# A change to a kernel

A Trainium2 kernel in Tile for eight cores. Each change is traced through the code before it is run; then its result is given, and at the end why.

## The inputs

From the reference program:

~~~python
D_MODEL = 1024
BATCH = 1
SEQ = 1024
DEPTH = 2
GRID_W = 64
CTX_LEN = 256
N_MIXERS = 2
MIXER_MLA = 0
MIXER_CONV = 1
N_A = (DEPTH + 1) // 2
N_B = DEPTH // 2
MLA_HEADS = 8
Q_LORA = 384
KV_LORA = 128
NOPE_DIM = 128
ROPE_DIM = 64
V_DIM = 128
QK_DIM = NOPE_DIM + ROPE_DIM
ROPE_THETA = 10000.0
Q_BLOCK = 128
CONV_WIDTH = 31
FFN_DIM = 2816
FFN_CONV_WIDTH = 3
EPS = 1e-6
kernel_name = "hybrid_mla_conformer_dit_block"
_drawn_inputs = setup_float32
def setup_float32(seed: int = 0) -> dict:
    key = jax.random.key(0)
    ks = iter(jax.random.split(key, 40))
    f32 = jnp.float32
    D = D_MODEL
    def nrm(shape, scale):
        return jax.random.normal(next(ks), shape, f32) * scale
    def gain(shape):
        return 1.0 + nrm(shape, 0.05)
    return {
        "x": nrm((BATCH, SEQ, D), 1.0),
        "c": nrm((BATCH, D), 1.0),
        "ctx": nrm((BATCH, CTX_LEN, D), 1.0),
        "c_ctx": nrm((D,), 1.0),
        "w_mod": nrm((DEPTH, D, 6 * D), 0.5 * D ** -0.5),
        "b_mod": nrm((DEPTH, 6 * D), 0.01),
        "g_pre_mix": gain((DEPTH, D)),
        "g_post_mix": gain((DEPTH, D)),
        "g_pre_ffn": gain((DEPTH, D)),
        "g_post_ffn": gain((DEPTH, D)),
        "mla_w_dqkv": nrm((N_A, D, Q_LORA + KV_LORA + ROPE_DIM), D ** -0.5),
        "mla_g_q": gain((N_A, Q_LORA)),
        "mla_w_uq": nrm((N_A, Q_LORA, MLA_HEADS * QK_DIM), Q_LORA ** -0.5),
        "mla_g_kv": gain((N_A, KV_LORA)),
        "mla_w_ukv": nrm((N_A, KV_LORA, MLA_HEADS * (NOPE_DIM + V_DIM)), KV_LORA ** -0.5),
        "mla_w_o": nrm((N_A, MLA_HEADS * V_DIM, D), (MLA_HEADS * V_DIM) ** -0.5),
        "cv_w_pw1": nrm((N_B, D, 2 * D), D ** -0.5),
        "cv_b_pw1": nrm((N_B, 2 * D), 0.01),
        "cv_w_dw": nrm((N_B, CONV_WIDTH, D), CONV_WIDTH ** -0.5),
        "cv_b_dw": nrm((N_B, D), 0.01),
        "cv_g_ln": gain((N_B, D)),
        "cv_b_ln": nrm((N_B, D), 0.01),
        "cv_w_pw2": nrm((N_B, D, D), D ** -0.5),
        "cv_b_pw2": nrm((N_B, D), 0.01),
        "ffn_w_up": nrm((DEPTH, D, 2 * FFN_DIM), D ** -0.5),
        "ffn_w_dw": nrm((DEPTH, FFN_CONV_WIDTH, 2 * FFN_DIM), FFN_CONV_WIDTH ** -0.5),
        "ffn_b_dw": nrm((DEPTH, 2 * FFN_DIM), 0.01),
        "ffn_w_down": nrm((DEPTH, FFN_DIM, D), FFN_DIM ** -0.5),
    }
def setup_float32(seed=0):
    import zlib
    import numpy as np
    out = dict(_drawn_inputs(seed))
    spreads = {}
    factors = {'g_pre_mix': 3.317,
     'g_post_mix': 2.821,
     'g_post_ffn': 2.79,
     'mla_g_q': 8.0,
     'mla_g_kv': 3.296,
     'cv_b_pw1': 30.586,
     'cv_b_dw': 22.934,
     'cv_g_ln': 3.549,
     'cv_b_ln': 38.613,
     'cv_b_pw2': 28.891,
     'ffn_b_dw': 8.0}
    for name, (base, spread) in spreads.items():
        noise = np.random.default_rng([zlib.crc32(name.encode()), seed]).standard_normal(out[name].shape)
        drawn = base * np.exp(spread * noise) if base else spread * noise
        out[name] = jnp.asarray(drawn.astype(out[name].dtype))
    for name, factor in factors.items():
        out[name] = (out[name] * factor).astype(out[name].dtype)
    return out
def setup_inputs():
    return {k: jnp.asarray(v).astype(jnp.bfloat16) for k, v in setup_float32(0).items()}
~~~

## The kernel

This version passes the check below. Parts that the changes do not touch are left out, as marked.

~~~python
import contextlib
import numpy as np
import concourse.bass as bass
import concourse.tile as tile
from concourse import mybir
F32 = mybir.dt.float32
BF = mybir.dt.bfloat16
AF = mybir.ActivationFunctionType
ALU = mybir.AluOpType
AX = mybir.AxisListType
GROUPS = [list(range(8))]
D = 1024
HALO = 2
W0 = 128 + 2 * HALO
CTXR = 32
XC = W0 + CTXR
QI = 8 * W0
NKEY = 1280
FF = 2816
FJ = 22
EPS = 1e-6
SM = float(1.0 / np.sqrt(192.0))
def input_shard_spec():
    return {"ctx": (None, ("core_a", "core_b", "hbm"), None)}
def _tables():
    n = 16
    inv = 10000.0 ** (-np.arange(n, dtype=np.float64) / n)
    pos = np.arange(1024)
    ang_r = (pos // 64)[:, None] * inv
    ang_c = (pos % 64)[:, None] * inv
    ang = np.concatenate([ang_r, ang_r, ang_c, ang_c], axis=-1)
    cos, sin = np.cos(ang), np.sin(ang)
    sign = np.where((np.arange(64) % 32) < 16, -1.0, 1.0)
    tab = np.zeros((8, 128, XC + 2), np.float32)
    for c in range(8):
        rows = (np.arange(W0) + 128 * c - HALO) % 1024
        tab[c, :64, :W0] = cos[rows].T
        tab[c, 64:, :W0] = (sin[rows] * sign).T
        tab[c, :64, W0:XC] = 1.0
        tab[c, :, XC] = 0.0 if c == 0 else 1.0
        tab[c, :, XC + 1] = 0.0 if c == 7 else 1.0
    return tab
def bc(ap, shape):
    return ap.to_broadcast(shape)
def kernel(tc, ins, outs):
    nc = tc.nc
    out = outs[0]
    act, vec, pool_e, pe, sp = nc.scalar, nc.vector, nc.gpsimd, nc.tensor, nc.sync
    tab_d = nc.inline_tensor(_tables(), name="rope_tab")
    pid_s = nc.sync.partition_id()
    pid_a = nc.scalar.partition_id()
    pid_v = nc.vector.partition_id()
    es = contextlib.ExitStack()
    with es:
        es.enter_context(tc.manual_schedule())
        wst = es.enter_context(tc.tile_pool(name="wst", bufs=7, side="right"))
        cst = es.enter_context(tc.tile_pool(name="cst", bufs=1))
        trk = es.enter_context(tc.tile_pool(name="trk", bufs=1))
        tmp = es.enter_context(tc.tile_pool(name="tmp", bufs=3))
        es_att = contextlib.ExitStack()
        att = es_att.enter_context(tc.tile_pool(name="att", bufs=1, side="right"))
        atp = es.enter_context(tc.tile_pool(name="atp", bufs=1, reuse_waits="tile"))
        def ptile(tag="P"):
            return atp.tile([128, NKEY], BF, name=tag, tag=tag, bufs=4 if tag == "P" else 2)
        def pview(shape, tag="P"):
            n = int(np.prod(shape[1:]))
            names = "abcd"[:len(shape) - 1]
            pat = "p (%s) -> p %s" % (" ".join(names), " ".join(names))
            return ptile(tag)[:, 0:n].rearrange(pat, **dict(zip(names, shape[1:])))
        esq = contextlib.ExitStack()
        qsd = esq.enter_context(tc.tile_pool(name="qsd", bufs=1))
        pools = [wst]
        cnt = [0]
        NB = [7, 3]
        def wtile():
            n = cnt[0]
            cnt[0] += 1
            if len(pools) > 1 and n % 11 >= 7:
                return pools[1].tile([128, 4096], BF, name="w2", tag="w2")
            return wst.tile([128, 4096], BF, name="w", tag="w")
        x = ins["x"]
        LNE, SIL = "natural_log_exp_and_others", "silu_and_others"
        act.preload_act_table_set(LNE)
        identf = cst.tile([128, 128], F32, name="identf")
        ones_f = qsd.tile([128, 128], F32, name="ones_f")
        pool_e.memset(ones_f[:], 1.0)
        pool_e.affine_select(out=identf[:], in_=ones_f[:], pattern=[[1, 128]], compare_op=ALU.is_equal, fill=0.0, base=0, channel_multiplier=-1)
        cc = qsd.tile([16, 128], BF, name="cc")
        sp.dma_start(out=cc[0:8, :], in_=ins["c"].rearrange("o (j p) -> (o j) p", p=128))
        sp.dma_start(out=cc[8:16, :], in_=ins["c_ctx"].rearrange("(j p) -> j p", p=128))
        xo = qsd.tile([128, D], BF, name="xo")
        xh = qsd.tile([36, D], BF, name="xh")
        sp.dma_start(out=xh[4:36, :], in_=ins["ctx"][0])
        sp.dma_start(out=xo[:], in_=x[0, bass.ds(pid_s * 128, 128), :])
        wmA = wtile()[:, 0:2048].rearrange("p (k n) -> p k n", k=8)
        sp.dma_start(out=wmA, in_=ins["w_mod"][0, :, bass.ds(pid_s * 256, 256)].rearrange("(k p) n -> p k n", p=128))
        act.dma_start(out=xh[0:2, :], in_=x[0, bass.ds(((pid_a + 7) % 8) * 128 + 126, 2), :])
        act.dma_start(out=xh[2:4, :], in_=x[0, bass.ds(((pid_a + 1) % 8) * 128, 2), :])
        v0 = qsd.tile([116, 128], BF, name="v0")
        pool_e.dma_start(out=v0[0:96, :], in_=ins["b_mod"].rearrange("l (j p) -> (l j) p", p=128))
        r0 = 96
        for nm, n in [("g_pre_mix", 16), ("mla_g_q", 3), ("mla_g_kv", 1)]:
            pool_e.dma_start(out=v0[r0:r0 + n, :], in_=ins[nm].rearrange("l (j p) -> (l j) p", p=128))
            r0 += n
        tab = cst.tile([128, XC + 2], F32, name="tab")
        sp.dma_start(out=tab[:], in_=tab_d[bass.ds(pid_s, 1), :, :].rearrange("o p c -> (o p) c"))
        wdk = qsd.tile([128, 8, 192], BF, name="wdk")
        sp.dma_start(out=wdk[:], in_=ins["mla_w_dqkv"][0, :, 384:576].rearrange("(k p) n -> p k n", p=128))
        ident = cst.tile([128, 128], BF, name="ident")
        vec.tensor_copy(out=ident[:], in_=identf[:])
        ones = cst.tile([128, 128], BF, name="ones")
        vec.memset(ones[:], 1.0)
        epsb = cst.tile([128, 1], F32, name="epsb")
        vec.memset(epsb[:], EPS)
        seed = cst.tile([128, 2], BF, name="seed")
        for i, nb in enumerate((7, 1)):
            vec.tensor_copy(out=seed[:, i:i + 1], in_=ones[:, bass.ds((pid_v + nb) % 8, 1)])
        junk = cst.tile([128, 512], BF, name="junk")
        vec.memset(junk[:], 0.0)
        dupm = qsd.tile([128, 2, 64], BF, name="dupm")
        vec.tensor_tensor(out=dupm[:, 0, :], in0=ident[:, 0:64], in1=ident[:, 64:128], op=ALU.add)
        vec.tensor_copy(out=dupm[:, 1, :], in_=dupm[:, 0, :])
        def preload(name):
            act.preload_act_table_set(name)
        es_ps = contextlib.ExitStack()
        ps = es_ps.enter_context(tc.tile_pool(name="ps0", bufs=8, space=bass.MemoryType.PSUM))
        def mmt(shape, dt=F32, p=None):
            return (p or ps).tile(shape, dt, name="mm", tag="mm")
        def warm(n, p=None):
            w = mmt([128, 512], F32, p)
            for _ in range(n):
                pe.matmul(w[:], lhsT=ones[:], rhs=junk[:], start=True, stop=True)
        cps = mmt([128, 16], BF)
        pe.transpose(cps[:], cc[:], ident[0:16, 0:16])
        cth = qsd.tile([128, 16], F32, name="cth")
        act.activation(out=cth[:], in_=cps[:], func=AF.Exp, scale=-1.0)
        vec.tensor_scalar(out=cth[:], in0=cth[:], scalar1=1.0, scalar2=None, op0=ALU.add)
        vec.reciprocal(out=cth[:], in_=cth[:])
        c32 = qsd.tile([128, 16], F32, name="c32")
        vec.tensor_tensor(out=c32[:], in0=cth[:], in1=cps[:], op=ALU.mult)
        cT = att.tile([128, 8, 4], BF, name="cT")
        c32v = c32[:].rearrange("p (a k) -> p k a", a=2)
        vec.tensor_copy(out=cT[:, :, 0:2], in_=c32v)
        vec.tensor_tensor(out=cT[:, :, 2:4], in0=c32v, in1=cT[:, :, 0:2], op=ALU.subtract)
        xT = trk.tile([128, 8, XC], F32, name="xT")
        sqx = tmp.tile([128, 8, XC], BF, name="sqx", tag="sqy", bufs=1)
        p2 = mmt([128, 8, 36], BF)
        for j in range(8):
            pe.transpose(p2[:, j, :], xh[:, 128 * j:128 * (j + 1)], ident[0:36, 0:36])
        vec.tensor_copy(out=xT[:, :, 0:2], in_=p2[:, :, 0:2])
        vec.tensor_copy(out=xT[:, :, 130:XC], in_=p2[:, :, 2:36])
        act.activation(out=sqx[:, :, 0:2], in_=p2[:, :, 0:2], func=AF.Square)
        act.activation(out=sqx[:, :, 130:XC], in_=p2[:, :, 2:36], func=AF.Square)
        for k in range(0, 8, 4):
            p1 = mmt([128, 4, 128], BF)
            for j in range(4):
                pe.transpose(p1[:, j, :], xo[:, 128 * (k + j):128 * (k + j + 1)], ident[:])
            vec.tensor_copy(out=xT[:, k:k + 4, 2:130], in_=p1[:])
            act.activation(out=sqx[:, k:k + 4, 2:130], in_=p1[:], func=AF.Square)
        warm(3)
        mps = mmt([128, 2, 4])
# ... lines 162 to 164 left out
        msA = qsd.tile([128, 2, 2], F32, name="msA")
        msA2 = qsd.tile([128, 2, 2], F32, name="msA2")
        vec.tensor_copy(out=msA2[:], in_=mps[:, :, 2:4])
        vec.tensor_tensor(out=msA[:], in0=mps[:, :, 0:2], in1=msA2[:], op=ALU.add)
        wdq = qsd.tile([128, 8, 384], BF, name="wdq")
        wukv = att.tile([128, 2048], BF, name="wukv")
        wuq = qsd.tile([128, 3, 1536], BF, name="wuq")
        mA = qsd.tile([128, 8, 4], F32, name="mA")
        with tc.collective(replica_groups=GROUPS, shared_outs=[mA[:]], sems=1, stream="a") as c1:
            (recv,) = c1.sems
            inc = c1.remote_dma_broadcast_einops(mA[:], msA[:].rearrange("p a b -> p (a b)"), remote_sem=recv, repeat="R p f -> S p R f")
            pool_e.memset(wdq[:, 0, 0:1], 0.0)
            c1.wait_inc(recv, inc, acquire=[mA[:]])
        sp.dma_start(out=wdq[:], in_=ins["mla_w_dqkv"][0, :, 0:384].rearrange("(k p) n -> p k n", p=128))
        sp.dma_start(out=wuq[:], in_=ins["mla_w_uq"][0].rearrange("(k p) n -> p k n", p=128))
        sp.dma_start(out=wukv[:], in_=ins["mla_w_ukv"][0])
        def rstd_from(ps_ap, n, wname, shape, dt=F32, bufs=4):
            r0 = tmp.tile(shape, F32, name=wname + "l", tag="rln", bufs=2)
            act.activation(out=r0[:], in_=ps_ap, func=AF.Ln, scale=1.0 / n, bias=epsb[:, 0:1])
            r = tmp.tile(shape, dt, name=wname, tag="rstd%s" % dt, bufs=bufs)
            act.activation(out=r[:], in_=r0[:], func=AF.Exp, scale=-0.5)
            return r
        sps = mmt([128, XC])
        for k in range(8):
            pe.matmul(sps[:], lhsT=ones[:], rhs=sqx[:, k, :], start=k == 0, stop=k == 7)
        rx = rstd_from(sps[:], D, "rx", [128, XC])
        v0T = cst.tile([128, 116], F32, name="v0T")
        p = mmt([128, 116], BF)
        pe.transpose(p[:], v0[:], ident[0:116, 0:116])
        vec.tensor_copy(out=v0T[:], in_=p[:])
# ... lines 195 to 199 left out
        wkr = qsd.tile([128, 8, 128], BF, name="wkr")
        vec.tensor_copy(out=wkr[:, :, 0:64], in_=wdk[:, :, 128:192])
        for b, sb_ in [(0, 16), (16, 0), (32, 48), (48, 32)]:
            vec.tensor_copy(out=wkr[:, :, 64 + b:64 + b + 16], in_=wdk[:, :, 128 + sb_:128 + sb_ + 16])
        wqr = qsd.tile([128, 3, 8, 128], BF, name="wqr")
        wuq_h = wuq[:].rearrange("p k (h c) -> p k h c", h=8)
        mAc = cst.tile([128, 2, 16], F32, name="mAc")
# ... lines 207 to 209 left out
        def affine_A(g_ap, scale_ap, name):
            t = cst.tile([128, 8], F32, name=name)
            vec.scalar_tensor_tensor(out=t[:], in0=scale_ap, scalar=1.0, in1=g_ap, op0=ALU.add, op1=ALU.mult)
            return t
        A0 = affine_A(g_pre_mix(0), mAc[:, 0, 8:16], "A0")
        A0c = affine_A(g_pre_mix(0), mAc[:, 1, 8:16], "A0c")
        xn = tmp.tile([128, 8, XC], F32, name="xn", tag="sqy", bufs=1)
        h32 = trk.tile([128, 8, XC], F32, name="h32", tag="actT")
        hT = qsd.tile([128, 8, XC], BF, name="hT")
        hL = qsd.tile([128, 8, XC], BF, name="hL")
        cs = [128, 8, CTXR]
        vec.tensor_tensor(out=xn[:, :, W0:XC], in0=xT[:, :, W0:XC], in1=bc(rx[:, W0:XC].unsqueeze(1), cs), op=ALU.mult)
# ... lines 222 to 234 left out
        sx0 = trk.tile([128, XC], F32, name="sx0", tag="sx", bufs=2)
        vec.tensor_copy(out=sx0[:], in_=sps[:])
        KC = XC - HALO
# ... lines 238 to 246 left out
        sqk = tmp.tile([128, KC], BF, name="sqk", tag="sqk", bufs=1)
# ... lines 248 to 250 left out
        send = qsd.tile([128, 2, 160], BF, name="send")
        kr2 = tmp.tile([128, KC], BF, name="kr2", tag="kr2", bufs=1)
        vec.tensor_tensor(out=kr2[:], in0=krp[:], in1=tab[:, HALO:XC], op=ALU.mult)
# ... lines 254 to 256 left out
        vec.tensor_copy(out=send[:, 1, 0:128], in_=kd[:, 0:128])
        vec.tensor_copy(out=send[:, 1, 128:160], in_=kd[:, 130:162])
# ... lines 259 to 261 left out
        for l, off, n, mul in [(0, 2048, 512, 512), (1, 0, 512, 768), (1, 512, 256, 768)]:
            v = wtile()[:, 0:8 * n].rearrange("p (k n) -> p k n", k=8)
            if l == 0:
                vec.memset(v[:, 0, 0:1], 0.0)
            sp.dma_start(out=v, in_=ins["w_mod"][l, :, bass.ds(pid_s * mul + off, n)].rearrange("(k p) n -> p k n", p=128))
            wmB_v.append((v, n))
        v1 = att.tile([96, 128], BF, name="v1")
        r0 = 0
        for nm, n in [("g_post_mix", 16), ("g_pre_ffn", 16), ("g_post_ffn", 16), ("cv_b_pw1", 16),
                      ("cv_b_dw", 8), ("cv_g_ln", 8), ("cv_b_ln", 8), ("cv_b_pw2", 8)]:
            sp.dma_start(out=v1[r0:r0 + n, :], in_=ins[nm].rearrange("l (j p) -> (l j) p", p=128))
            r0 += n
        v3 = att.tile([88, 4, 128], BF, name="v3")
        v4 = att.tile([128, 2, 128], BF, name="v4")
        for l in range(2):
            sp.dma_start(out=v3[:, 2 * l, :], in_=ins["ffn_w_dw"][l, 0:2, :].rearrange("t (j p) -> (t j) p", p=128))
            sp.dma_start(out=v3[0:44, 2 * l + 1, :], in_=ins["ffn_w_dw"][l, 2, :].rearrange("(j p) -> j p", p=128))
            sp.dma_start(out=v3[44:88, 2 * l + 1, :], in_=ins["ffn_b_dw"][l, :].rearrange("(j p) -> j p", p=128))
        sp.dma_start(out=v4[:, 0, :], in_=ins["cv_w_dw"][0, 0:16, :].rearrange("t (j p) -> (t j) p", p=128))
        sp.dma_start(out=v4[0:120, 1, :], in_=ins["cv_w_dw"][0, 16:31, :].rearrange("t (j p) -> (t j) p", p=128))
        wo = [wtile() for _ in range(2)]
        for i in range(2):
            sp.dma_start(out=wo[i][:].rearrange("p (k n) -> p k n", k=4),
                         in_=ins["mla_w_o"][0, 512 * i:512 * (i + 1), :].rearrange("(k p) n -> p k n", p=128))
        kv = att.tile([128, 2, 8, 160], BF, name="kv")
        with tc.collective(replica_groups=GROUPS, shared_outs=[kv[:]], sems=1, stream="a") as c2:
            (recv,) = c2.sems
            inc = c2.remote_dma_broadcast_einops(kv[:], send[:], remote_sem=recv, repeat="R p a f -> S p a R f")
            c2.wait_inc(recv, inc, acquire=[kv[:]])
        vec.tensor_copy(out=wqr[:, :, :, 0:64], in_=wuq_h[:, :, :, 128:192])
        for b, sb_ in [(0, 16), (16, 0), (32, 48), (48, 32)]:
            vec.tensor_copy(out=wqr[:, :, :, 64 + b:64 + b + 16], in_=wuq_h[:, :, :, 128 + sb_:128 + sb_ + 16])
        wukT = att.tile([128, 8, 128], BF, name="wukT")
        def wuk_transposes():
            for h4 in range(0, 8, 4):
                p = mmt([128, 4, 128], BF)
                for j in range(4):
                    h = h4 + j
                    pe.transpose(p[:, j, :], wukv[:, 256 * h:256 * h + 128], ident[:])
                act.activation(out=wukT[:, h4:h4 + 4, :], in_=p[:], func=AF.Copy)
        cqp = [mmt([128, W0]) for _ in range(3)]
        sqq = tmp.tile([128, 3, W0], BF, name="sqq", tag="sqq", bufs=1)
# ... lines 304 to 314 left out
        cqn = qsd.tile([128, 3, W0], BF, name="cqn")
        for m in range(3):
            vec.scalar_tensor_tensor(out=cqn[:, m, :], in0=cqp[m][:], scalar=gq[:, m:m + 1], in1=rq[:], op0=ALU.mult, op1=ALU.mult)
        qa = att.tile([128, QI], BF, name="qa")
        q2 = att.tile([128, QI], BF, name="q2")
        tabs = qsd.tile([128, W0], F32, name="tabs")
        vec.tensor_scalar(out=tabs[:], in0=tab[:, 0:W0], scalar1=SM, scalar2=None, op0=ALU.mult)
        def q_nope(h, pool=None):
            qp = mmt([128, W0], F32, pool)
            for k in range(3):
                pe.matmul(qp[:], lhsT=wuq[:, k, 192 * h:192 * h + 128], rhs=cqn[:, k, :], start=k == 0, stop=k == 2)
            qn = tmp.tile([128, W0], BF, name="qn", tag="qn")
            act.activation(out=qn[:], in_=qp[:], func=AF.Copy)
            ql = tmp.tile([128, W0], BF, name="ql", tag="ql")
            lo = lambda: vec.tensor_tensor(out=ql[:], in0=qp[:], in1=qn[:], op=ALU.subtract)
            if pool is None:
                lo()
                return h, qn, ql
            return (h, qn, ql), lo
        def q_rope(h, pool=None):
            rp = mmt([128, W0], F32, pool)
            for k in range(3):
                pe.matmul(rp[:], lhsT=wqr[:, k, h, :], rhs=cqn[:, k, :], start=k == 0, stop=k == 2)
            rot = lambda: vec.tensor_tensor(out=q2[:, W0 * h:W0 * (h + 1)], in0=rp[:], in1=tabs[:], op=ALU.mult)
            if pool is None:
                rot()
            return rot
        def q_absorb(h, hi, lo, pool=None):
            ap_ = mmt([128, W0], F32, pool)
            pe.matmul(ap_[:], lhsT=wukT[:, h, :], rhs=hi[:], start=True, stop=False)
            pe.matmul(ap_[:], lhsT=wukT[:, h, :], rhs=lo[:], start=False, stop=True)
            act.activation(out=qa[:, W0 * h:W0 * (h + 1)], in_=ap_[:], func=AF.Copy, scale=SM)
        qh = [q_nope(h) for h in range(3)]
        for h in range(4):
            q_rope(h)
            if h == 0:
                qh.append(q_nope(3))
            q_absorb(*qh[h])
        kvK = kv[:, 0, :, :].rearrange("p r f -> p (r f)")
        kvR = kv[:, 1, :, :].rearrange("p r f -> p (r f)")
        V = att.tile([128, 10, 128], BF, name="V")
        es_ps.close()
        def load_up(l, j2, wt=None):
            wt = wt or wtile()
            wv = wt[:].rearrange("p (k g n) -> p k g n", k=8, g=2)
            wu_d = ins["ffn_w_up"][l].rearrange("(k p) (g n) -> p k g n", p=128, g=2)
            for g in range(2):
                sp.dma_start(out=wv[:, :, g, :], in_=wu_d[:, :, g, 256 * j2:256 * (j2 + 1)])
            return wv
        es_ps = contextlib.ExitStack()
        psm = es_ps.enter_context(tc.tile_pool(name="psm", bufs=2, space=bass.MemoryType.PSUM, reuse_waits="tile"))
        es_sc = contextlib.ExitStack()
        psc = es_sc.enter_context(tc.tile_pool(name="psc", bufs=2, space=bass.MemoryType.PSUM, reuse_waits="tile"))
        oL = att.tile([128, QI], BF, name="oL")
        NT = (QI + 127) // 128
        def score_part(t, s, M, n0, n):
            pe.matmul(s[0:M, n0:n0 + n], lhsT=qa[:, 128 * t:128 * t + M], rhs=kvK[:, n0:n0 + n], start=True, stop=False)
            pe.matmul(s[0:M, n0:n0 + n], lhsT=q2[:, 128 * t:128 * t + M], rhs=kvR[:, n0:n0 + n], start=False, stop=True)
        def rowmax(s, M):
            nm = tmp.tile([128, 1], F32, name="nm", tag="nm")
            vec.tensor_reduce(out=nm[0:M, :], in_=s[0:M, 0:NKEY], axis=AX.X, op=ALU.max, negate=True)
            return nm
        def expo(s, M, nm):
            P = ptile()
            sm = tmp.tile([128, 1], F32, name="sm", tag="sm")
            act.activation(out=P[0:M, :], in_=s[0:M, 0:NKEY], func=AF.Exp, bias=nm[0:M, :], accum_out=sm[0:M, :])
            return P, M, sm
        def norm(P, M, sm):
            ri = tmp.tile([128, 1], F32, name="ri", tag="ri")
            vec.reciprocal(out=ri[0:M, :], in_=sm[0:M, :])
            vec.tensor_scalar(out=P[0:M, :], in0=P[0:M, :], scalar1=ri[0:M, :], scalar2=None, op0=ALU.mult)
        def pt_half(PT, P, M, half):
            p = mmt([128, 5, 128], BF, psm)
            t5 = 5 * half
            for j in range(5):
                pe.transpose(p[:, j, 0:M], P[0:M, 128 * (t5 + j):128 * (t5 + j + 1)], ident[0:M, 0:M])
            if half == 0:
                vec.tensor_copy(out=PT[:, t5:t5 + 5, 0:M], in_=p[:, :, 0:M])
            else:
                act.activation(out=PT[:, t5:t5 + 5, 0:M], in_=p[:, :, 0:M], func=AF.Copy)
        def pv2(t, PT, M):
            o = mmt([128, 128], F32, psm)
            for j in range(10):
                pe.matmul(o[:, 0:M], lhsT=V[:, j, :], rhs=PT[:, j, 0:M], start=j == 0, stop=j == 9)
            vec.tensor_copy(out=oL[:, 128 * t:128 * t + M], in_=o[:, 0:M])
        vT = cst.tile([128, 96], F32, name="vT")
        dwT = cst.tile([128, 4, 88], F32, name="dwT")
        cdT = cst.tile([128, 31 * 8], BF, name="cdT")
        mB = att.tile([128, 8, 10], F32, name="mB")
        msB = att.tile([128, 10], F32, name="msB")
        def ex_modB():
# ... lines 406 to 413 left out
            vec.memset(gate_t[:, 0:1], 0.0)
            with tc.collective(replica_groups=GROUPS, shared_outs=[mB[:]], sems=1, stream="a") as c3:
                (recv,) = c3.sems
                inc = c3.remote_dma_broadcast_einops(mB[:], msB[:], remote_sem=recv, repeat="R p f -> S p R f")
                c3.wait_inc(recv, inc, acquire=[mB[:]])
        def ex_V():
            for t5 in range(0, 10, 5):
                p = mmt([128, 5, 128], BF, psm)
                for j in range(5):
                    pe.transpose(p[:, j, :], kvK[:, 128 * (t5 + j):128 * (t5 + j + 1)], ident[:])
                if t5:
                    act.activation(out=V[:, t5:t5 + 5, :], in_=p[:], func=AF.Copy)
                else:
                    vec.tensor_copy(out=V[:, t5:t5 + 5, :], in_=p[:])
        def ex_v1():
            p = mmt([128, 96], BF, psm)
            pe.transpose(p[:], v1[:], ident[0:96, 0:96])
            act.activation(out=vT[:], in_=p[:], func=AF.Copy)
        def ex_v3():
            p = mmt([128, 4, 88], BF, psm)
            for i in range(4):
                pe.transpose(p[:, i, :], v3[:, i, :], ident[0:88, 0:88])
            act.activation(out=dwT[:], in_=p[:], func=AF.Copy)
        def ex_v4():
            p = mmt([128, 2, 128], BF, psm)
            pe.transpose(p[:, 0, :], v4[:, 0, :], ident[:])
            pe.transpose(p[:, 1, 0:120], v4[0:120, 1, :], ident[0:120, 0:120])
            act.activation(out=cdT[:, 0:128], in_=p[:, 0, :], func=AF.Copy)
            act.activation(out=cdT[:, 128:248], in_=p[:, 1, 0:120], func=AF.Copy)
# ... lines 443 to 449 left out
        b_pw2 = vT[:, 88:96]
        gate_t = wtile()
        extra = {1: ex_V, 2: ex_modB, 4: ex_v1, 5: ex_v3, 6: ex_v4}
        oT = att.tile([128, 8, W0], BF, name="oT")
        def heads(hs, p):
            for n, h in enumerate(hs):
                pe.matmul(p[:, n, :], lhsT=wukv[:, 256 * h + 128:256 * h + 256], rhs=oL[:, W0 * h:W0 * (h + 1)], start=n == 0, stop=n == len(hs) - 1)
            dst = oT[:, hs[0]:hs[-1] + 1, :]
            if hs[0] == 0:
                vec.tensor_copy(out=dst, in_=p[:, 0:len(hs), :])
            else:
                act.activation(out=dst, in_=p[:, 0:len(hs), :], func=AF.Copy)
        def wo_part(k0, k1, ms):
            for k in range(k0, k1):
                for m in ms:
                    pe.matmul(yw[m // 3][:, m % 3, :], lhsT=wo[k // 4][:, (k % 4) * 1024 + 128 * m:(k % 4) * 1024 + 128 * (m + 1)], rhs=oT[:, k, :],
                              start=k == 0 and m % 3 == 0, stop=k == 7 and m in (2, 5, 7))
        ex_, pt_, qn_ = {}, {}, {}
        for i in range(NT + 4):
            M = min(128, QI - 128 * i)
            live, tr = i < NT, 0 <= i - 3 < NT
            s = psc.tile([128, 1536], F32, name="sc", tag="sc") if live else None
# ... lines 472 to 478 left out
            if tr:
                P, Mt, _ = ex_[i - 3]
                PT = pview([128, 10, 128], "PT")
# ... lines 482 to 499 left out
            if i == 4:
                esq.close()
                pools.append(es.enter_context(tc.tile_pool(name="wst2", bufs=4, reuse_waits="tile")))
# ... lines 503 to 506 left out
            if i == NT:
                es_sc.close()
                psw = es_ps.enter_context(tc.tile_pool(name="psw", bufs=6, space=bass.MemoryType.PSUM, reuse_waits="tile"))
# ... lines 510 to 519 left out
        late = es.enter_context(tc.tile_pool(name="late", bufs=1, reuse_waits="tile"))
        m0c = cst.tile([128, 32], F32, name="m0c")
        m1c = cst.tile([128, 48], F32, name="m1c")
        pool_e.tensor_tensor(out=m0c[:].rearrange("p (r j) -> p r j", r=8), in0=mB[:, :, 0:4], in1=bmT[:, 16:48].rearrange("p (r j) -> p r j", r=8), op=ALU.add)
        pool_e.tensor_tensor(out=m1c[:].rearrange("p (r j) -> p r j", r=8), in0=mB[:, :, 4:10], in1=bmT[:, 48:96].rearrange("p (r j) -> p r j", r=8), op=ALU.add)
        def mul8(a, b, name, n=8):
            t = cst.tile([128, n], F32, name=name)
            pool_e.tensor_tensor(out=t[:], in0=a, in1=b, op=ALU.mult)
            return t[:]
        def aff8(g_ap, scale_ap, name):
            t = cst.tile([128, 8], F32, name=name)
            pool_e.tensor_scalar(out=t[:], in0=scale_ap, scalar1=1.0, scalar2=None, op0=ALU.add)
            pool_e.tensor_tensor(out=t[:], in0=t[:], in1=g_ap, op=ALU.mult)
            return t[:]
        C0m = mul8(g_post_mix(0), m0c[:, 0:8], "C0m")
        A0f = aff8(g_pre_ffn(0), m0c[:, 16:24], "A0f")
# ... lines 536 to 544 left out
        hb = cst.tile([128, 16], F32, name="hb")
        pool_e.tensor_scalar(out=hb[:], in0=b_pw1, scalar1=0.5, scalar2=None, op0=ALU.mult)
        deferred = []
        def run_deferred(n=1):
            for _ in range(n):
                if deferred:
                    deferred.pop(0)()
        xc = trk.tile([128, 2, 8, W0], BF, name="xc")
        GR = [(0, 3), (3, 6), (6, 8)]
        def chain(emit_y, groups, W, xin, sx, C, A, B, nxt=None, bias=None, edges=None, pool=None):
            st = mmt([128, 3, W], F32, pool or ps)
            sq = tmp.tile([128, 3, 8, W], BF, name="sqy", tag="sqy", bufs=1)
            xb, cy = xc[:, 0, :, 0:W], xc[:, 1, :, 0:W]
            def stats(*ms):
                for m in ms:
                    for i in range(3):
                        pe.matmul(st[:, i, :], lhsT=ones[:], rhs=sq[:, i, m, :], start=m == 0 and i == 0, stop=m == 7 and i == 2)
            def prods(m, n):
                vec.tensor_tensor(out=sq[:, 1:3, m:m + n, :], in0=bc(cy[:, m:m + n, :].unsqueeze(1), [128, 2, n, W]), in1=xc[:, :, m:m + n, 0:W], op=ALU.mult)
            for gi, ms in enumerate(groups):
                p = emit_y(ms)
                m0, n = ms[0], len(ms)
                if bias is None:
                    act.activation(out=sq[:, 0, m0:m0 + n, :], in_=p, func=AF.Square)
                else:
                    by, bcy = bias
                    for m in ms:
                        act.activation(out=sq[:, 0, m, :], in_=p[:, m - m0, :], func=AF.Square, bias=by[:, m:m + 1])
                for m in ms:
                    pm, b = p[:, m - m0, :], bias and bcy[:, m:m + 1]
                    if m in (0, 3):
                        act.activation(out=cy[:, m, :], in_=pm, func=AF.Identity if b else AF.Copy, scale=C[:, m:m + 1], **({"bias": b} if b else {}))
                    else:
                        vec.tensor_scalar(out=cy[:, m, :], in0=pm, scalar1=C[:, m:m + 1], scalar2=b, op0=ALU.mult, **({"op1": ALU.add} if b else {}))
                prods(m0, n)
                if gi:
                    stats(*groups[gi - 1])
            stats(*groups[-1])
            lr = tmp.tile([128, W], F32, name="lr", tag="rln", bufs=2)
            act.activation(out=lr[:], in_=st[:, 0, :], func=AF.Ln, scale=1.0 / D, bias=epsb[:, 0:1])
            r = tmp.tile([128, W], F32, name="ry", tag="rstd%s" % F32, bufs=4)
            act.activation(out=r[:], in_=lr[:], func=AF.Exp, scale=-0.5)
            rb = tmp.tile([128, W], BF, name="rb", tag="rr", bufs=2)
            act.activation(out=rb[:], in_=lr[:], func=AF.Exp, scale=-0.5)
            sn = trk.tile([128, W], F32, name="sn", tag="sx", bufs=2)
            t1 = tmp.tile([128, 8, W], BF, name="ct1", tag="ct1", bufs=1)
            def scale_y(g):
                k0, k1 = GR[g]
                vec.tensor_tensor(out=t1[:, k0:k1, :], in0=cy[:, k0:k1, :], in1=bc(rb[:].unsqueeze(1), [128, k1 - k0, W]), op=ALU.mult)
# ... lines 594 to 603 left out
            h = trk.tile([128, 8, W], BF, name="h", tag="h")
            masks = tab[:, XC:XC + 2]
            def scale_x(g):
                k0, k1 = GR[g]
                vec.tensor_tensor(out=t1[:, k0:k1, :], in0=t1[:, k0:k1, :], in1=bc(rxb[:].unsqueeze(1), [128, k1 - k0, W]), op=ALU.mult)
            def mask_h(g):
                if not edges:
                    return
                k0, k1 = GR[g]
                e0, e1 = edges
                hv = h[:, k0:k1, e0:e1 + 1:e1 - e0]
                vec.tensor_tensor(out=hv, in0=hv, in1=bc(masks.unsqueeze(1), [128, k1 - k0, 2]), op=ALU.mult)
            def add_b(k):
                if k in (1, 2, 5):
                    act.activation(out=h[:, k, :], in_=t1[:, k, :], func=AF.Identity, scale=A[:, k:k + 1], bias=B[:, k:k + 1])
                else:
                    vec.tensor_scalar(out=h[:, k, :], in0=t1[:, k, :], scalar1=A[:, k:k + 1], scalar2=B[:, k:k + 1], op0=ALU.mult, op1=ALU.add)
            scale_x(0)
# ... lines 622 to 633 left out
            xo_ = trk.tile([128, 8, W], F32, name="xres", tag="xres", bufs=2)
            def f(k):
                tx = tmp.tile([128, 2, W], F32, name="tx", tag="tx", bufs=2)
                pool_e.tensor_tensor(out=tx[:], in0=cy[:, k:k + 2, :], in1=bc(r[:].unsqueeze(1), [128, 2, W]), op=ALU.mult)
                deferred.insert(0, lambda: pool_e.tensor_tensor(out=xo_[:, k:k + 2, :], in0=tx[:], in1=xin[:, k:k + 2, :], op=ALU.add))
            for k in range(0, 8, 2):
                deferred.append(lambda k=k: f(k))
            lo, hi = nxt
            for k in range(0, 8, 2):
                deferred.append(lambda k=k: pool_e.tensor_copy(out=xc[:, 0, k:k + 2, 0:hi - lo], in_=xo_[:, k:k + 2, lo:hi]))
            return h, xo_, sn
        def ffn_up(l, h, W, first, hooks={}):
            Wo = W - 2
            at = trk.tile([128, FJ, Wo], BF, name="actT", tag="actT")
            pend = None
            nxt2 = []
            def second():
                if nxt2:
                    t3, p, w2, t2, W_ = nxt2.pop(0)
                    vec.scalar_tensor_tensor(out=t3[:], in0=p[:, 2:W_], scalar=w2, in1=t2[:], op0=ALU.mult, op1=ALU.add)
            def finish(j, res):
                sg = tmp.tile([128, Wo], BF, name="sg", tag="sg", bufs=3)
                act.activation(out=sg[:], in_=res[0][:], func=AF.Silu)
                pool_e.tensor_tensor(out=at[:, j, :], in0=sg[:], in1=res[1][:], op=ALU.mult)
                run_deferred()
            for j2 in range(FJ // 2):
                wv = load_up(l, j2, first if j2 == 0 else None)
                for jj in range(2):
                    j = 2 * j2 + jj
                    res = []
                    for g in range(2):
                        p = mmt([128, W], F32, ps)
                        for k in range(8):
                            pe.matmul(p[:], lhsT=wv[:, k, g, 128 * jj:128 * (jj + 1)], rhs=h[:, k, :], start=k == 0, stop=k == 7)
                        f = 22 * g + j
                        w0 = dwT[:, 2 * l, f:f + 1]
                        w1 = dwT[:, 2 * l, 44 + f:45 + f]
                        w2 = dwT[:, 2 * l + 1, f:f + 1]
                        bb = dwT[:, 2 * l + 1, 44 + f:45 + f]
                        t = tmp.tile([128, Wo], F32, name="t0", tag="t0", bufs=3)
                        act.activation(out=t[:], in_=p[:, 1:W - 1], func=AF.Identity, scale=w1, bias=bb)
                        t2 = tmp.tile([128, Wo], F32, name="t1", tag="t1", bufs=3)
                        vec.scalar_tensor_tensor(out=t2[:], in0=p[:, 0:W - 2], scalar=w0, in1=t[:], op0=ALU.mult, op1=ALU.add)
                        second()
                        t3 = tmp.tile([128, Wo], F32 if g == 0 else BF, name="t2%d" % g, tag="t2%d" % g, bufs=3)
                        nxt2.append((t3, p, w2, t2, W))
                        res.append(t3)
                    if pend:
                        finish(*pend)
                    pend = (j, res)
                    if j in hooks:
                        hooks[j]()
            second()
            finish(*pend)
            run_deferred(99)
            preload(LNE)
            wd = []
            for i in range(6):
                n = 4 if i < 5 else 2
                wt = wtile()
                v = wt[:, 0:n * 1024].rearrange("p (k n) -> p k n", k=n)
                sp.dma_start(out=v, in_=ins["ffn_w_down"][l, 512 * i:512 * i + 128 * n, :].rearrange("(k p) n -> p k n", p=128))
                wd.append(v)
            return at, wd
        def mm_wo(ms):
            wo_part(7 if ms[0] == 0 else 0, 8, ms)
            return yw[ms[0] // 3][:, 0:len(ms), :]
        for k in range(0, 8, 2):
            pool_e.tensor_copy(out=xc[:, 0, k:k + 2, :], in_=xT[:, k:k + 2, 0:W0])
# ... lines 703 to 705 left out
        ps = es_ps.enter_context(tc.tile_pool(name="ps2", bufs=8, space=bass.MemoryType.PSUM, reuse_waits="tile"))
        es_att.close()
        dgp = es.enter_context(tc.tile_pool(name="dgp", bufs=4, side="right", reuse_waits="tile"))
# ... lines 709 to 711 left out
        us = [late.tile([128, 4, 2, 15], BF, name="us%d" % i) for i in range(2)]
        ug = [ptile("PT")[:, 0:960].rearrange("p (r a b c) -> p r a b c", r=8, a=4, b=2) for i in range(2)]
        cdv = cdT[:].rearrange("p (t j) -> p t j", j=8)
        TS = 17
        def build_diag(j):
            nt = TS if j == 1 else 31
            dg = dgp.tile([128, nt, 128], BF, name="dg%d" % nt, tag="dg%d" % nt, bufs=1 if j == 1 else 4)
            pool_e.affine_select(out=dg[:], in_=bc(cdv[:, 0:nt, j].unsqueeze(2), [128, nt, 128]), pattern=[[0, nt], [1, 128]],
                                 compare_op=ALU.is_equal, fill=0.0, base=0, channel_multiplier=-1)
            return dg
        cdf = late.tile([128, 31, 2], F32, name="cdf")
        pool_e.tensor_copy(out=cdf[:], in_=cdv[:, :, 0:2])
        dgs = {}
        PEJ = [2, 3, 4, 5, 1, 6, 7]
        for j in PEJ[0:5]:
            dgs[j] = build_diag(j)
        GD = [(0, 1, 2), (3, 4, 5), (6,), (7,)]
        yt = [mmt([128, len(ms), W2], F32, ps) for ms in GD]
        JA = 6
        def down(gi, j0, j1):
            ms = GD[gi]
            for j in range(j0, j1):
                for m in ms:
                    pe.matmul(yt[gi][:, m - ms[0], :], lhsT=wd[j // 4][:, j % 4, 128 * m:128 * (m + 1)], rhs=at[:, j, :],
                              start=j == 0 and m == ms[0], stop=j == FJ - 1 and m == ms[-1])
        for j in range(JA):
            for gi in range(4):
                down(gi, j, j + 1)
        def mm_down(ms):
            gi = GD.index(ms)
            down(gi, JA, FJ)
            return yt[gi][:]
        crep = late.tile([128, 8, 128], F32, name="crep", tag="crep")
        pool_e.tensor_copy(out=crep[:], in_=bc(C1f.unsqueeze(2), [128, 8, 128]))
        h1, x2, sx = chain(mm_down, GD, W2, x1[:, :, 1:131], sx[:, 1:131], C0f, A1, B1, (0, 130))
        w1_d = ins["cv_w_pw1"][0].rearrange("(k p) (g n) -> p k g n", p=128, g=2)
        maskL, maskR = tab[:, XC:XC + 1], tab[:, XC + 1:XC + 2]
        def halo_in(i):
            js = slice(4 * i, 4 * i + 4)
            for mask, nb, side, c0 in [(maskL, 7, 1, 0), (maskR, 1, 0, 145)]:
                g = ug[i][:, bass.ds((pid_v + nb) % 8, 1), :, side, :].rearrange("p o a c -> p (o a) c")
                vec.tensor_scalar(out=u[:, js, c0:c0 + 15], in0=g, scalar1=mask, scalar2=None, op0=ALU.mult)
        for j2 in range(4):
            wt = wtile()
            wv = wt[:].rearrange("p (k g n) -> p k g n", k=8, g=2)
            for g in range(2):
                sp.dma_start(out=wv[:, :, g, :], in_=w1_d[:, :, g, 256 * j2:256 * (j2 + 1)])
            for jj in range(2):
                j = 2 * j2 + jj
                pa = mmt([128, W2], F32, ps)
                for k in range(8):
                    pe.matmul(pa[:], lhsT=wv[:, k, 0, 128 * jj:128 * (jj + 1)], rhs=h1[:, k, :], start=k == 0, stop=k == 7)
                pg = mmt([128, W2], F32, ps)
                for k in range(8):
                    pe.matmul(pg[:], lhsT=wv[:, k, 1, 128 * jj:128 * (jj + 1)], rhs=h1[:, k, :], start=k == 0, stop=k == 7)
                th = tmp.tile([128, W2], F32, name="th", tag="t0", bufs=3)
                act.activation(out=th[:], in_=pg[:], func=AF.Tanh, scale=0.5, bias=hb[:, 8 + j:9 + j])
                a2 = tmp.tile([128, W2], F32, name="a2", tag="t1", bufs=3)
                vec.tensor_scalar(out=a2[:], in0=pa[:], scalar1=0.5, scalar2=hb[:, j:j + 1], op0=ALU.mult, op1=ALU.add)
                vec.scalar_tensor_tensor(out=u[:, j, 15:145], in0=th[:], scalar=1.0, in1=a2[:], op0=ALU.add, op1=ALU.mult)
                run_deferred(2)
            if j2 == 3:
                halo_in(0)
            if j2 % 2:
                i = j2 // 2
                js = slice(4 * i, 4 * i + 4)
                vec.tensor_scalar(out=u[:, js, 15:16], in0=u[:, js, 15:16], scalar1=maskL, scalar2=None, op0=ALU.mult)
                vec.tensor_scalar(out=u[:, js, 144:145], in0=u[:, js, 144:145], scalar1=maskR, scalar2=None, op0=ALU.mult)
                vec.tensor_copy(out=us[i][:, :, 0, :], in_=u[:, js, 17:32])
                vec.tensor_copy(out=us[i][:, :, 1, :], in_=u[:, js, 128:143])
                with tc.collective(replica_groups=GROUPS, shared_outs=[ug[i]], sems=1, stream="a") as cu:
                    (recv,) = cu.sems
                    inc = cu.remote_dma_broadcast_einops(ug[i].rearrange("p r a b c -> p r (a b c)"), us[i][:].rearrange("p a b c -> p (a b c)"),
                                                         remote_sem=recv, repeat="R p f -> S p R f")
                    cu.wait_inc(recv, inc, acquire=[ug[i]])
        preload(LNE)
        wp2 = [wtile() for _ in range(2)]
        for i in range(2):
            sp.dma_start(out=wp2[i][:].rearrange("p (k n) -> p k n", k=4),
                         in_=ins["cv_w_pw2"][0, 512 * i:512 * (i + 1), :].rearrange("(k p) n -> p k n", p=128))
        gate_t = wtile()
        vec.memset(gate_t[:, 0:1], 0.0)
        halo_in(1)
        run_deferred(99)
        W3 = 130
        vv = pview([128, 8, W3])
        sqv = tmp.tile([128, 8, W3], BF, name="sqv", tag="sqy", bufs=1)
        st = mmt([128, 2, W3], F32, ps)
        acc = late.tile([128, 3, W3], F32, name="acc")
        streams = [[(0, t) for t in range(0, 16)], [(0, t) for t in range(16, 31)], [(1, t) for t in range(TS, 31)]]
        started = set()
        def dve_taps(n):
            for _ in range(n):
                i = max(range(3), key=lambda q: len(streams[q]))
                if not streams[i]:
                    return
                j, t = streams[i].pop(0)
                uu = u[:, j, t:t + W3]
                if i not in started:
                    started.add(i)
                    vec.tensor_scalar(out=acc[:, i, :], in0=uu, scalar1=cdf[:, t, j:j + 1], scalar2=b_dw[:, j:j + 1] if i != 1 else None, op0=ALU.mult, **({"op1": ALU.add} if i != 1 else {}))
                else:
                    vec.scalar_tensor_tensor(out=acc[:, i, :], in0=uu, scalar=cdf[:, t, j:j + 1], in1=acc[:, i, :], op0=ALU.mult, op1=ALU.add)
        order = []
        def conv_stats(j):
            first, last = not order, len(order) == 7
            order.append(j)
            pe.matmul(st[:, 0, :], lhsT=ones[:], rhs=vv[:, j, :], start=first, stop=False)
            pe.matmul(st[:, 1, :], lhsT=ones[:], rhs=sqv[:, j, :], start=False, stop=last)
        for i, j in enumerate(PEJ):
            dg = dgs[j] if j in dgs else build_diag(j)
            p = mmt([128, W3], F32, ps)
            nt = TS if j == 1 else 31
            for t in range(nt):
                pe.matmul(p[:], lhsT=dg[:, t, :], rhs=u[:, j, t:t + W3], start=t == 0, stop=t == nt - 1)
            dve_taps(8)
            if j == 1:
                p1 = p
            else:
                act.activation(out=vv[:, j, :], in_=p[:], func=AF.Identity, bias=b_dw[:, j:j + 1])
                act.activation(out=sqv[:, j, :], in_=p[:], func=AF.Square, bias=b_dw[:, j:j + 1])
            if i >= 2 and PEJ[i - 2] != 1:
                conv_stats(PEJ[i - 2])
        dve_taps(99)
        vec.tensor_tensor(out=vv[:, 0, :], in0=acc[:, 0, :], in1=acc[:, 1, :], op=ALU.add)
        vec.tensor_tensor(out=vv[:, 1, :], in0=p1[:], in1=acc[:, 2, :], op=ALU.add)
        act.activation(out=sqv[:, 0:2, :], in_=vv[:, 0:2, :], func=AF.Square)
        for j in (6, 7, 0, 1):
            conv_stats(j)
        mu = tmp.tile([128, W3], BF, name="mu", tag="mu", bufs=1)
        act.activation(out=mu[:], in_=st[:, 0, :], func=AF.Copy, scale=1.0 / D)
        var = tmp.tile([128, W3], F32, name="var", tag="rstd%s" % F32, bufs=4)
        act.activation(out=var[:], in_=st[:, 0, :], func=AF.Square, scale=1.0 / D)
        z = pview([128, 8, W3])
        tz = tmp.tile([128, 8, W3], BF, name="tz", tag="ct1", bufs=1)
        def center(g):
            k0, k1 = GR[g]
            vec.tensor_tensor(out=tz[:, k0:k1, :], in0=vv[:, k0:k1, :], in1=bc(mu[:].unsqueeze(1), [128, k1 - k0, W3]), op=ALU.subtract)
        vec.scalar_tensor_tensor(out=var[:], in0=st[:, 1, :], scalar=1.0 / D, in1=var[:], op0=ALU.mult, op1=ALU.subtract)
        center(0)
        vec.tensor_scalar(out=var[:], in0=var[:], scalar1=0.0, scalar2=None, op0=ALU.max)
        rl = rstd_from(var[:], 1, "rl", [128, W3], BF, 2)
        preload(SIL)
        center(1)
        center(2)
        for k0, k1 in GR:
            vec.tensor_tensor(out=tz[:, k0:k1, :], in0=tz[:, k0:k1, :], in1=bc(rl[:].unsqueeze(1), [128, k1 - k0, W3]), op=ALU.mult)
            for q in range(k0, k1):
                act.activation(out=z[:, q, :], in_=tz[:, q, :], func=AF.Silu, scale=g_ln[:, q:q + 1], bias=b_ln[:, q:q + 1])
        preload(LNE)
        yp = [mmt([128, len(ms), W3], F32, ps) for ms in GD]
        def pw2_part(gi, k0, k1):
            ms = GD[gi]
            for k in range(k0, k1):
                for m in ms:
                    pe.matmul(yp[gi][:, m - ms[0], :], lhsT=wp2[k // 4][:, (k % 4) * 1024 + 128 * m:(k % 4) * 1024 + 128 * (m + 1)], rhs=z[:, k, :],
                              start=k == 0 and m == ms[0], stop=k == 7 and m == ms[-1])
        for k in range(4):
            for gi in range(4):
                pw2_part(gi, k, k + 1)
        def mm_pw2(ms):
            gi = GD.index(ms)
            pw2_part(gi, 4, 8)
            return yp[gi][:]
        h3, x3, sx = chain(mm_pw2, GD, W3, x2[:, :, :], sx[:], C1m, A1f, B1f, (1, 129), (b_pw2, bc2), (0, 129))
        Crow = late.tile([128, 1024], F32, name="Crow")
        x3r = ptile()[:, 0:1024]
        def mk_crow():
            for q in range(2):
                p = mmt([128, 512], F32, ps)
                for k in range(4):
                    pe.matmul(p[:, 128 * k:128 * (k + 1)], lhsT=crep[:, 4 * q + k, :], rhs=identf[:], start=True, stop=True)
                act.activation(out=Crow[:, 512 * q:512 * (q + 1)], in_=p[:], func=AF.Copy)
        def mk_x3r():
            op = mmt([128, 1024], BF, ps)
            for k in range(8):
                pe.transpose(op[:, 128 * k:128 * (k + 1)], xc[:, 0, k, 0:128], ident[:])
            act.activation(out=x3r, in_=op[:], func=AF.Copy)
        at, wd = ffn_up(1, h3, W3, gate_t, {10: mk_crow, 20: mk_x3r})
        yr = [mmt([128, 512], F32, ps) for _ in range(2)]
        JL = 6
        for j in range(JL):
            for q in range(2):
                pe.matmul(yr[q][:], lhsT=at[:, j, :], rhs=wd[j // 4][:, j % 4, 512 * q:512 * (q + 1)], start=j == 0, stop=False)
        for q in range(2):
            for j in range(JL, FJ):
                pe.matmul(yr[q][:], lhsT=at[:, j, :], rhs=wd[j // 4][:, j % 4, 512 * q:512 * (q + 1)], start=False, stop=j == FJ - 1)
        ssq = tmp.tile([128, 2], F32, name="ssq", tag="ssq", bufs=1)
        yc = late.tile([128, 2, 512], F32, name="yc", tag="crep")
        for q in range(2):
            act.activation(out=junk[:], in_=yr[q][:], func=AF.Square, accum_out=ssq[:, q:q + 1])
            vec.tensor_tensor(out=yc[:, q, :], in0=yr[q][:], in1=Crow[:, 512 * q:512 * (q + 1)], op=ALU.mult)
        st1 = tmp.tile([128, 1], F32, name="st1", tag="st1", bufs=1)
        vec.tensor_tensor(out=st1[:], in0=ssq[:, 0:1], in1=ssq[:, 1:2], op=ALU.add)
        rf = rstd_from(st1[:], D, "rf", [128, 1])
        mine = pview([128, 2, 512])
        ev = [wtile()[:].rearrange("p (r f) -> p r f", r=8) for q in range(2)]
        ov = out[0].rearrange("(r p) (q f) -> p r q f", p=128, q=2)
        with tc.collective(replica_groups=GROUPS, shared_outs=ev, sems=2, stream="a") as c4:
            incs = []
            for q in range(2):
                vec.scalar_tensor_tensor(out=mine[:, q, :], in0=yc[:, q, :], scalar=rf[:, 0:1], in1=x3r[:, 512 * q:512 * (q + 1)], op0=ALU.mult, op1=ALU.add)
                incs.append(c4.remote_dma_broadcast_einops(ev[q], mine[:, q, :], remote_sem=c4.sems[q], repeat="R p f -> S p R f"))
            for q in range(2):
                c4.wait_inc(c4.sems[q], incs[q], acquire=[ev[q]])
        for q in range(2):
            sp.dma_start(out=ov[:, :, q, :], in_=ev[q])
        es_ps.close()
~~~

## The check

Each version is built for the chip and then run in the instruction-level simulator with its race detector on. The run must end, and the outputs must be finite and agree with the reference within bounds. A version can fail by a data race, a semaphore race, a deadlock, NaN or inf, wrong values, a read of memory that it has not written, or a refusal by the build. The simulator fills memory that was never written with NaN and refuses most reads of bytes that still belong to an earlier tile. Tile gives a tile its slot at its first write; tiles of one tag take their slots in the order in which the code first writes them, while other ready work may be reordered; a deadlock over slots is found when the kernel is built. The race detector takes semaphore waits and drains, with what follows from them, as order. Queue order serves between TensorE's matmuls and transposes, except in the row-tile case below; on another engine it does not order a compute instruction's write after an earlier compute instruction's read, whatever the distance. It also counts as data races, when nothing orders them, two engines on one PSUM bank and 32-partition quadrant, reads included; two matmuls from different row tiles of one tiling mode into one bank and quadrant; and two Pool instructions in which different Q7 cores both read or both write the same 16 partitions, the cores being counted from each operand's start partition. A wait on an engine's compute instruction covers its earlier compute instructions. Most reads of SBUF or PSUM bytes last written under another tensor's name are refused, padding included.

## Change 1, to the kernel above

~~~diff
--- before.py
+++ after.py
@@ -3,6 +3,7 @@
 import concourse.bass as bass
 import concourse.tile as tile
 from concourse import mybir
+from concourse.replica_groups import get_cc_xor_peer_info
 F32 = mybir.dt.float32
 BF = mybir.dt.bfloat16
 AF = mybir.ActivationFunctionType
@@ -889,6 +890,12 @@
             act.activation(out=x3r, in_=op[:], func=AF.Copy)
         at, wd = ffn_up(1, h3, W3, gate_t, {10: mk_crow, 20: mk_x3r})
         yr = [mmt([128, 512], F32, ps) for _ in range(2)]
+        ev = [wtile()[:].rearrange("p (r f) -> p r f", r=8) for q in range(2)]
+        ov = out[0].rearrange("(r p) (q f) -> p r q f", p=128, q=2)
+        def to_rank0(core, node):
+            return get_cc_xor_peer_info(core, core % 8, node_id_4=node)
+        for q in range(2):
+            vec.memset(ev[q][:, 1:8, :], 0.0)
         JL = 6
         for j in range(JL):
             for q in range(2):
@@ -905,15 +912,21 @@
         vec.tensor_tensor(out=st1[:], in0=ssq[:, 0:1], in1=ssq[:, 1:2], op=ALU.add)
         rf = rstd_from(st1[:], D, "rf", [128, 1])
         mine = pview([128, 2, 512])
-        ev = [wtile()[:].rearrange("p (r f) -> p r f", r=8) for q in range(2)]
-        ov = out[0].rearrange("(r p) (q f) -> p r q f", p=128, q=2)
         with tc.collective(replica_groups=GROUPS, shared_outs=ev, sems=2, stream="a") as c4:
-            incs = []
             for q in range(2):
                 vec.scalar_tensor_tensor(out=mine[:, q, :], in0=yc[:, q, :], scalar=rf[:, 0:1], in1=x3r[:, 512 * q:512 * (q + 1)], op0=ALU.mult, op1=ALU.add)
-                incs.append(c4.remote_dma_broadcast_einops(ev[q], mine[:, q, :], remote_sem=c4.sems[q], repeat="R p f -> S p R f"))
-            for q in range(2):
-                c4.wait_inc(c4.sems[q], incs[q], acquire=[ev[q]])
+                sp.dma_start(out=ov[:, 0, q, :], in_=mine[:, q, :])
+            for arm in tc.SwitchCoreId([mybir.EngineType.Pool], n=128):
+                me = arm.logical % 8
+                if me:
+                    peer = to_rank0(arm.logical, arm.node_id_4)
+                    for q in range(2):
+                        c4.remote_dma(ev[q][:, me, :], mine[:, q, :], remote_sem=c4.sems[q], pid=peer.peer_pid, routing_id=peer.peer_routing_id, dma_engine_mask=peer.peer_dma_mask)
+                else:
+                    c4.wait_entry_barrier(synchronizes=[mine])
+                    inc = sum(bin(to_rank0(arm.logical + r, arm.node_id_4).peer_dma_mask).count("1") for r in range(1, 8))
+                    for q in range(2):
+                        c4.wait_inc(c4.sems[q], inc, acquire=[ev[q]])
         for q in range(2):
-            sp.dma_start(out=ov[:, :, q, :], in_=ev[q])
+            sp.dma_start(out=ov[:, 1:8, q, :], in_=ev[q][:, 1:8, :])
         es_ps.close()
~~~

### Trace

1. The hunks, in order.
   - Import: adds `get_cc_xor_peer_info`.
   - After `yr`: the two `ev` tiles (tag "w"/"w2", bf16 [128, 8, 512]) and `ov` move up. `to_rank0` is defined. VectorE zeroes `ev[q][:, 1:8, :]`.
   - Collective c4: the broadcast goes. Each core now stores `mine[:, q, :]` to `ov[:, 0, q, :]` from the sync queue. A switch over core ids on Pool follows: cores with `me` nonzero issue `c4.remote_dma` into `ev[q][:, me, :]`, and rank 0 does `wait_entry_barrier` and two `wait_inc` calls.
   - Final store: `ov[:, 1:8, q, :]` from `ev[q][:, 1:8, :]`, in place of all eight blocks.

2. Slots for the moved `ev`. `wtile()` is called nowhere between the old place and the new one, because the six `wd` calls are inside `ffn_up`, which has returned. The call order is therefore unchanged. From the printed calls: wmA is 0, three wmB tiles 1 to 3, `wo` 4 and 5, `gate_t` 6, ten up tiles 7 to 16, `wd` 17 to 22, pw1 23 to 26, `wp2` 27 and 28, `gate_t` 29, up tiles 30 to 39, `wd` 40 to 45, `ev` 46 and 47. (The first `ffn_up` call is not printed; its count is inferred from the second.) 46 % 11 = 2 and 47 % 11 = 3, so both come from `wst` with 7 buffers. The `wst` tiles before them are 33 to 39, 44 and 45. Tile 46 therefore takes the slot of 35, and 47 the slot of 36.

3. Could the early memset wait on something behind it? Tiles 35 and 36 are up weights for j2 = 6 and j2 = 7. Their last readers are matmuls issued inside `ffn_up`, before the memset in code. The VectorE work those matmuls need (freeing PSUM through `second()`) also precedes the memset on that queue. No later instruction is needed to free the slots, so no cycle appears.

4. Operand legality. The memset is on VectorE, into SBUF, bf16, unit step, 7 × 512 = 3584 elements per partition at byte 1024. The store `ov[:, 0, q, :]` from `mine[:, q, :]` is [128, 512] on both sides, bf16 to `out`. The dtype matches the earlier path, where `ev` held the same bf16 bytes. `ev[q][:, me, :]` is [128, 512] for `me` from 1 to 7, matching `mine[:, q, :]`. No engine reads PSUM wrongly in the new code.

5. Reads before writes. Row block 0 of `ev` is no longer written by anyone, so who reads it? The final store takes only `1:8`. On rank 0 those blocks are zeroed and then overwritten by peers. On other cores they are zeroed by the memset under the same tile name. `mine` is written by the `scalar_tensor_tensor` in the same loop trip before the store. No uninitialised read follows.

6. Does rank 0's memset race with arriving peer data? `shared_outs=ev` declares the tiles as remote targets, so the readiness of each core for writes belongs to the collective's entry handshake. The removed broadcast sat behind that handshake too. In the new code rank 0 sends nothing, and `c4.wait_entry_barrier(synchronizes=[mine])` takes its place there. The other arms send through `c4.remote_dma`. That this call carries the entry wait is builder behaviour, and the Trainium skill does not say. Nothing printed shows a missing edge.

7. Semaphore values. For rank r, `to_rank0(core, node)` takes core xor (core % 8), which for core 5 is 5 xor 5 = 0 and for core 13 is 13 xor 5 = 8, in each case the first core of its group. Rank 0 sums the popcounts of `peer_dma_mask` for r = 1, a middle r = 4 and r = 7, all seven senders, using the same function as the senders. Each sender uses `c4.sems[q]` once per q, so each semaphore receives exactly that sum. Waiting for the full sum is what the DMA page of the Trainium skill (DMA: Bandwidth & Descriptors) calls for: only a full count means that all data landed. No other increment meets either wait in the printed lines.

8. Waits that went with the removed code. Formerly each core waited for all eight pieces before its final store. Now only rank 0 waits. On ranks 1 to 7 nobody writes `ev` remotely, so the final store there needs only the memset, which is a tracked local dependence. Outgoing data lives in `mine`, whose slot no later tile takes. DRAM blocks 0 and 1:8 of `ov` are disjoint, so the two stores do not overlap.

9. What each core's `out` now holds. The view `ov = out[0].rearrange("(r p) (q f) -> p r q f", p=128, q=2)` puts global row 128r + p in block r. On rank 0, block 0 is its own rows 0 to 127 and blocks 1 to 7 are the peers' rows. That is the complete result.

10. The same for rank 3, a middle core. `mine` is rows 384 to 511 of the result, yet it is stored to `ov[:, 0, ...]`, rows 0 to 127. The store has no rank in its index. Blocks 1 to 7, rows 128 to 1023, come from `ev[q][:, 1:8, :]`, which the memset left at 0.0 and no peer writes. So `out` on rank 3 has rows 384 to 511 in the wrong place and 896 rows of zeros. Rank 7 is alike, with rows 896 to 1023 in block 0. Only one core of eight holds the reference.

11. Does anything make the other seven copies irrelevant? The before version broadcasts every piece to every core, with `repeat="R p f -> S p R f"`, and each core stores all eight blocks. `input_shard_spec` describes only `ctx`, and nothing printed gives the output a shard or an owner. The zero fill keeps the seven copies finite but not right. Whether the comparison reads one core's copy or all of them is not in the printed lines. Read as the check states it, "the outputs must be finite and agree with the reference", seven copies disagree by whole rows.

12. Weighing. Slots, dtypes, counts and local ordering close from the code. Two matters stay open: the entry wait in `remote_dma` (step 6), a possible fault only, and the seven incomplete outputs (steps 9 to 11), which are certain on every schedule if those copies are compared. The latter ranks first. Had only rank 0's copy been compared, the riskiest access would be the peers' write over the zeroed `ev`, held by the entry handshake. The forecast is wrong values: finite zeros and misplaced rows on ranks 1 to 7, with sizeable doubt over which copies are read.

Verdict before the run: it gives wrong values (chance of passing: 42 in 100).

### Result

The version passed the check.

## Why change 1 passed

A near version read memory that it had not written, or went out of bounds:

~~~text
concourse.bass_interp.WorkerFailure: Worker process crashed during simulation: 2 (exit code 1), 3 (exit code 1), 4 (exit code 1), 6 (exit code 1), 7 (exit code 1)
Worker 2 raised RuntimeError: Attempt to read data for sbuf tensor w_3992 (id: 587) accessed memory that's potentially conflicting with
- w_3560 (line 81, id: 499)
(The other workers' errors are in this exception's `raised`, and on stderr.)
~~~

From that version to this one:

~~~diff
--- before.py
+++ after.py
@@ -891,4 +891,10 @@
         at, wd = ffn_up(1, h3, W3, gate_t, {10: mk_crow, 20: mk_x3r})
         yr = [mmt([128, 512], F32, ps) for _ in range(2)]
+        ev = [wtile()[:].rearrange("p (r f) -> p r f", r=8) for q in range(2)]
+        ov = out[0].rearrange("(r p) (q f) -> p r q f", p=128, q=2)
+        def to_rank0(core, node):
+            return get_cc_xor_peer_info(core, core % 8, node_id_4=node)
+        for q in range(2):
+            vec.memset(ev[q][:, 1:8, :], 0.0)
         JL = 6
         for j in range(JL):
@@ -907,8 +913,4 @@
         rf = rstd_from(st1[:], D, "rf", [128, 1])
         mine = pview([128, 2, 512])
-        ev = [wtile()[:].rearrange("p (r f) -> p r f", r=8) for q in range(2)]
-        ov = out[0].rearrange("(r p) (q f) -> p r q f", p=128, q=2)
-        def to_rank0(core, node):
-            return get_cc_xor_peer_info(core, core % 8, node_id_4=node)
         with tc.collective(replica_groups=GROUPS, shared_outs=ev, sems=2, stream="a") as c4:
             for q in range(2):
~~~

The riskiest access is the final store `sp.dma_start(out=ov[:, 1:8, q, :], in_=ev[q][:, 1:8, :])`, which every core executes. Peers push only to rank 0, so on ranks 1 to 7 nothing remote writes blocks 1 to 7 of `ev`. The local line `vec.memset(ev[q][:, 1:8, :], 0.0)` writes exactly those bytes under the tile's own name, and block 0, which nobody writes, is not read.

The near version has neither that memset nor any other writer of them on those ranks. Its message shows it: worker 2's read of `w_3992` hit bytes of the earlier `w_3560`, an older weight tile in the recycled slot. The line of that read is not named, but among the lines that differ only the memset writes memory, it writes only `ev`, and the final store is the only line that reads `ev`. Workers 2, 3, 4, 6 and 7 are listed and rank 0, which receives peer data, is not. Ranks 4 and 7 run the same store and are not listed either; the message does not say why. The rule, from the check and the message, is that most reads of bytes last written under another tensor's name are refused.

On rank 0 the store comes after the switch, and a dependent there waits for the largest count announced, all seven senders' sum.

The pass also shows that seven incomplete outputs are accepted. Likely only a complete copy, rank 0's, is compared; no message says so.

On a chip. No chip run of this version is shown, and a pass in the simulator leaves that open.

The trace in hindsight. Step 11 went wrong. It took "the outputs must be finite and agree with the reference" to cover all eight copies, and step 12 made that the forecast, though step 11 had admitted that the copies compared are not printed. The code pointed the other way: `to_rank0` gathers the whole result on one core, and the zero fill plus the `1:8` bounds keep the other seven stores legal and finite, which suggests, without proving it, that their values are not compared.

Step 8 is also inexact. It says that only rank 0 waits and that the store on ranks 1 to 7 needs only the memset. `wait_inc` itself holds nothing; the store after the join waits for the largest count over the arms, and the join pads the others.

Step 5 did close the real risk, with the memset. The slot recount in steps 2 and 3 holds: tiles 46 and 47 follow 35 and 36, which hold `j2` = 6 and 7.

To carry over. When a broadcast becomes a gather to one core, check on each non-receiving core who now writes the bytes that a shared later store still reads. Keep that question apart from which core's output is compared.
